# A change to a kernel

A Trainium2 kernel in Tile for eight cores. Each change is traced through the code before it is run; then its result is given, and at the end why.

## The inputs

From the reference program:

~~~python
D_MODEL = 1024
BATCH = 1
SEQ = 512
DEPTH = 2
D_FF = ((8 * D_MODEL // 3 + 127) // 128) * 128
D_CONV = D_MODEL
CONV_WIDTH = 31
CONV_GROUPS = 8
D_RNN = ((4 * D_MODEL // 3 + 127) // 128) * 128
RNN_BLOCKS = 16
RNN_BLOCK = D_RNN // RNN_BLOCKS
RNN_CONV_WIDTH = 4
RG_LRU_C = 8.0
LN_EPS = 1e-5
D_IN = 2 * D_CONV + 2 * D_RNN + 2 * D_MODEL
SPLITS = [D_CONV, 2 * D_CONV, 2 * D_CONV + D_RNN, 2 * D_CONV + 2 * D_RNN, 2 * D_CONV + 2 * D_RNN + D_MODEL]
DEEPNORM_ALPHA = (2 * DEPTH) ** 0.25
DEEPNORM_BETA = (8 * DEPTH) ** -0.25
kernel_name = "hybrid_conformer_conv_rglru_deepnorm"
~~~

The reference program's inputs, by name, type and shape, before any split over the cores:

~~~text
x: bfloat16 [1, 512, 1024]
ffn1_w_gu: bfloat16 [2, 1024, 5632]
ffn1_w_down: bfloat16 [2, 2816, 1024]
ln1_g: bfloat16 [2, 1024]
ln1_b: bfloat16 [2, 1024]
mix_w_in: bfloat16 [2, 1024, 6912]
mix_b_in: bfloat16 [2, 6912]
conv_dw_w: bfloat16 [2, 31, 1024]
conv_dw_b: bfloat16 [2, 1024]
conv_gn_g: bfloat16 [2, 1024]
conv_gn_b: bfloat16 [2, 1024]
conv_w_proj: bfloat16 [2, 1024, 1024]
rnn_conv_w: bfloat16 [2, 4, 1408]
rnn_conv_b: bfloat16 [2, 1408]
rnn_w_a: bfloat16 [2, 16, 88, 88]
rnn_b_a: bfloat16 [2, 1408]
rnn_w_x: bfloat16 [2, 16, 88, 88]
rnn_b_x: bfloat16 [2, 1408]
rnn_lambda: bfloat16 [2, 1408]
rnn_w_proj: bfloat16 [2, 1408, 1024]
mix_w_out: bfloat16 [2, 1024, 1024]
ln2_g: bfloat16 [2, 1024]
ln2_b: bfloat16 [2, 1024]
ffn2_w_gu: bfloat16 [2, 1024, 5632]
ffn2_w_down: bfloat16 [2, 2816, 1024]
ln3_g: bfloat16 [2, 1024]
ln3_b: bfloat16 [2, 1024]
~~~

## The kernel

This version passes the check below. Parts that the changes do not touch are left out, as marked.

~~~python
import concourse.bass as bass
from concourse import mybir
F32 = mybir.dt.float32
BF16 = mybir.dt.bfloat16
I32 = mybir.dt.int32
ACT = mybir.ActivationFunctionType
ALU = mybir.AluOpType
ET = mybir.EngineType
S = 512
D = 1024
FF = 352
RB = 88
L = 2
# ... lines 14 to 20 stand in the diff
GROUPS = [list(range(8))]
CWS = [192, 160, 160]
NCH = len(CWS)
OFF = [sum(CWS[:c]) for c in range(NCH)]
RWS = [w // 8 for w in CWS]
RMAX = max(RWS)
FFT = [(0, 128), (128, 128), (256, 96)]
CORES = ("core_a", "core_b", "hbm")
def input_shard_spec():
    return {
        "ffn1_w_down": (None, CORES, None),
        "ffn2_w_down": (None, CORES, None),
        "conv_dw_w": (None, None, CORES),
        "conv_dw_b": (None, CORES),
        "conv_gn_g": (None, CORES),
# ... lines 36 to 47 left out
class Scheduler:
    HAND_OVER = {"pe": 0.20, "act": 0.15, "dve": 0.12, "pool": 0.12}
    SETS = {"silu": (18,), "exp": (0, 6, 22), "tanh": (0, 2, 8, 10, 11, 12, 18), "sqrt": (3, 23), "softplus": (24,)}
# ... lines 51 to 57 left out
    def chain(self, key, deps, *ops, tail=0.0):
        assert key not in self.chains, key
        self.chains[key] = (list(deps), ops, tail)
    def load(self, behind, fn, costs):
        self.loads.append((list(behind), fn, costs))
    def ranks(self, rows):
        succ = {}
        for key, (deps, ops, tail) in self.chains.items():
            for d in deps:
                succ.setdefault(d, []).append(key)
        rank = {}
        def visit(k):
            if k not in rank:
                deps, _, tail = self.chains[k]
                ops = rows[k]
                own = tail
                for o in ops:
# ... lines 75 to 82 left out
    def plan(self, known, bias):
        chains = self.chains
        rows = {k: c[1][bias.get(("row", k), 0)] for k, c in chains.items()}
        succ, rank = self.ranks(rows)
        done = {}
        free = {"pe": 0.4, "act": 0.0, "dve": 0.0, "pool": 0.0}
# ... lines 89 to 91 left out
        heads, events = {}, []
        place = {k: i for i, k in enumerate(chains)}
        queue, next_piece = [], 0.0
        loads = [(set(b), i) for i, (b, fn, costs) in enumerate(self.loads)]
        def open_chain(k):
            heads[k] = [0, max([done[d] for d in chains[k][0]], default=0.0), [], rank[k]]
        def complete(k, at):
# ... lines 99 to 103 left out
            for n in list(loads):
                if n[0] <= done.keys():
                    loads.remove(n)
                    i = n[1]
                    events.append(("load", i))
# ... lines 109 to 120 left out
        for k, at in known.items():
            complete(k, at)
        last_pe = 0.0
        while heads or queue:
            best = None
            for k, (n, at, ends, rk) in heads.items():
                eng, cost, fn, opt = rows[k][n]
# ... lines 128 to 150 left out
            eng, _, fn, opt = rows[k][n]
# ... lines 152 to 182 left out
    def emit(self, events, issue, warm):
        for ev in events:
            if ev[0] == "op":
                fn, eng = ev[6:8]
# ... lines 187 to 196 left out
def c_act(n, psum=False, aps=0):
    return (0.05 if psum else 0.092) + 0.00083 * n + 0.095 * aps
def c_dve(n, fast=1):
    return (66 + n / fast) / 960.0
def kernel(tc, ins, outs):
    nc = tc.nc
    out = outs[0]
    te, ve, se, ge, sy = nc.tensor, nc.vector, nc.scalar, nc.gpsimd, nc.sync
# ... lines 205 to 211 left out
    ):
        def mm_(*a, **k):
            last["pe"] = te.matmul(*a, **k).ins
        def tr_(*a, **k):
            last["pe"] = te.transpose(*a, **k).ins
        def psum(dt=F32):
            return pp.tile([128, 512] if dt == F32 else [128, 1024], dt, tag="ps", bufs=Scheduler.BANKS, name="ps")
        pieces = []
        last = {}
        def piece(tag, cost, out, in_):
            pieces.append((tag, cost, out, in_))
        def issue(paced=True):
            tag, cost, o, i = pieces.pop(0)
            d = sy.dma_start(out=o, in_=i)
            if paced and "pe" in last:
                tc.add_manual_dep(d.ins, last["pe"].name, mybir.DependencyInfo(mybir.DependencyClass.Sync, mybir.DependencyReason.DATA), reason="pace")
# ... lines 228 to 232 left out
        for r in range(0, CWS[0], 128):
            n = min(128, CWS[0] - r)
            x0.append(cp.tile([n, D], BF16, name=f"x0{r}"))
            se.dma_start(out=x0[-1][:], in_=ins["x"][0, r:r + n, :])
        pid = sy.partition_id()
        xin = cp.tile([128, D], BF16, name="xin")
        def load_gu(name, l, tag, first=False):
# ... lines 240 to 242 left out
            w = ins[name + "_w_gu"]
            gs = w[l, :, bass.ds(pid * FF, FF)].rearrange("(k p) f -> p k f", p=128)
            us = w[l, :, bass.ds(pid * FF + 8 * FF, FF)].rearrange("(k p) f -> p k f", p=128)
            for dst, sr in ((g, gs), (u, us)):
                for k in range(0, NT, 2):
                    piece(tag, 0.55, dst[:, k:k + 2, :], sr[:, k:k + 2, :])
                if dst is g and k == NT - 2 and first:
                    for c in range(1, NCH):
                        piece("x", 0.12, xin[32 * c:32 * c + RWS[c], :], ins["x"][0, bass.ds(pid * RWS[c] + OFF[c], RWS[c]), :])
            return g, u, wt[:, 2 * NT * FF:].rearrange("p (k f) -> p k f", k=3)
        def load_d(name, l, tag, d):
            wd = ins[name + "_w_down"]
# ... lines 255 to 261 left out
        def load_mix(l):
            w = ins["mix_w_in"]
# ... lines 264 to 266 left out
            for i, (o, n) in enumerate(offs):
                sr = w[l, :, bass.ds(pid * n + o, n)].rearrange("(k p) f -> p k f", p=128)
                if i == 2:
                    t = B["wi2"]
# ... lines 271 to 276 left out
                m.append(t)
            wa = mw.tile([RB + 1, 2, RB], BF16, tag="wa", name="wa")
            piece(tag, 0.2, wa[0:RB], ins["rnn_w_a"][l].rearrange("b i j -> i b j"))
            piece(tag, 0.1, wa[RB:RB + 1].rearrange("o b j -> o (b j)"), ins["rnn_b_a"][l:l + 1])
            wx = mw.tile([RB + 1, 2, RB], BF16, tag="wx", name="wx")
            piece(tag, 0.2, wx[0:RB], ins["rnn_w_x"][l].rearrange("b i j -> i b j"))
            piece(tag, 0.1, wx[RB:RB + 1].rearrange("o b j -> o (b j)"), ins["rnn_b_x"][l:l + 1])
            tag = ("mixo", l)
            wc = mw.tile([128, NT, 128], BF16, tag="wc", name="wc")
            sr = ins["conv_w_proj"][l].rearrange("(k p) f -> p k f", p=128)
# ... lines 287 to 289 left out
            sr = ins["rnn_w_proj"][l].rearrange("(k p) f -> p k f", p=RB)
# ... lines 291 to 293 left out
            piece(tag, 0.75, wo[:], ins["mix_w_out"][l])
# ... lines 295 to 300 left out
        B = {}
        B["wi2"] = cp.tile([128, 3, NT, 128], BF16, name="wi2")
        ve.memset(B["wi2"][:, 0:2, :, RB:128], 0.0)
        ident = cp.tile([128, 128], BF16, name="ident")
        ge.memset(ident[:], 1.0)
        ge.affine_select(out=ident[:], in_=ident[:], compare_op=ALU.is_equal, fill=0.0, base=0,
                         pattern=[[-1, 128]], channel_multiplier=1)
        idle = cp.tile([128, 512], BF16, name="idle")
        ve.memset(idle[:], 0.0)
        idle_ps = pp.tile([128, 512], F32, tag="idle", name="idle_ps")
        def warm(n):
            for _ in range(n):
                mm_(idle_ps[:], idle[:, 0:128], idle[:], start=True, stop=True)
        ones_d = cp.tile([128, 128], BF16, name="ones_d")
        ve.memset(ones_d[:], 1.0 / D)
        ones_c = cp.tile([128, 128], BF16, name="ones_c")
        ve.memset(ones_c[:], 1.0 / 128)
        ident_a = cp.tile([128, 128], BF16, name="ident_a")
        eps_t = cp.tile([128, 1], F32, name="eps_t")
        ve.memset(eps_t[:], EPS)
        eps_r = cp.tile([128, 1], F32, name="eps_r")
        ve.memset(eps_r[:], EPS * 0.375 ** 2)
        rrt = []
        for i in range(NCH):
# ... lines 325 to 344 stand in the diff
        small_b += [(vb[68 + 4 * i:72 + 4 * i, :], lambda off=off: ins["mix_b_in"][:, off:off + 2048].rearrange(
            "l (g c) -> l g c", g=2)[:, :, bass.ds(pidg * 128, 128)]) for i, off in enumerate([0, 4864])]
        small_b += [(vr[16 + 4 * i:20 + 4 * i, :], lambda n=n: ins[n].rearrange("l (b p) -> (l b) p", p=RB))
                    for i, n in enumerate(["rnn_conv_b"])]
        small_b += [(vr[20:24, :], lambda: ins["rnn_b_a"].rearrange("l (b p) -> (l b) p", p=RB))]
        small_b += [(vr[24 + 4 * l:28 + 4 * l, :], lambda l=l: ins["mix_b_in"][l, 2048:2048 + 2816].rearrange(
            "(g c) -> g c", g=2)[:, bass.ds(pidg * 2 * RB, 2 * RB)].rearrange("g (b p) -> g b p", p=RB)) for l in range(L)]
        V = {}
        def prep_norms():
            pst = psum(BF16)
            tr_(pst[:, 0:96], va[:], ident[0:96, 0:96])
            lnv = cp.tile([128, 96], BF16, name="lnv")
            ve.tensor_copy(lnv[:], pst[:, 0:96])
            V["lnv"] = lnv
        def spread_norms():
            lnv = V["lnv"]
            lnf = cp.tile([128, 12, NT, RMAX], BF16, name="lnf")
            ge.tensor_copy(lnf[:].rearrange("p v t r -> p (v t) r"), lnv[:].unsqueeze(2).to_broadcast([128, 96, RMAX]))
            V["lnf"] = lnf
        def decay(n):
            if n == 0:
                V["pl"] = psum(BF16)
                tr_(V["pl"][0:RB, 0:4], vl[:], ident[0:4, 0:4])
            elif n == 1:
                V["spl"] = cp.tile([RB, 4], F32, name="spl")
                se.activation(V["spl"][:], V["pl"][0:RB, 0:4], ACT.Softplus, scale=-1.0)
            else:
                V["m4sp"] = cp.tile([RB, 4], F32, name="m4sp")
                ve.tensor_scalar(out=V["m4sp"][:], in0=V["spl"][:], scalar1=-4.0, scalar2=None, op0=ALU.mult)
        def prep_vectors(n):
            if n == 0:
# ... lines 376 to 387 stand in the diff
            elif n == 4:
                V["psb"] = psum()
                mm_(V["psb"][:, 0:2], ones_c[:], V["dwb"][:], start=True, stop=True)
            elif n == 5:
# ... lines 392 to 399 stand in the diff
        def scaled(e, out, in_, scalar):
            if e == "act":
# ... lines 402 to 412 stand in the diff
        sc = Scheduler()
        xT = {}
        xown = {}
        E = {}
        def tile(name, c, shape, dt=BF16, tag=None, bufs=1):
            t = ap.tile(shape, dt, tag=f"{tag or name}{c}", bufs=bufs, name=f"{name}{c}")
            E[name, c] = t
            return t
        def pe(n, fn, c=None, **opt):
            return ("pe", n, fn, opt)
        def act(cost, fn, **opt):
            return ("act", cost, fn, opt)
        def dve(cost, fn, **opt):
            return ("dve", cost, fn, opt)
        def both(c_d, c_a, fn, **opt):
            return ("dve/act", (c_d, c_a), fn, opt)
        def pool(cost, fn, **opt):
            return ("pool", cost, fn, opt)
        U = [w * 0.000513 for w in CWS]
        HOP = [0.0455 * r for r in RWS]
        def bank(name, c, dt=F32):
            E[name, c] = psum(dt)
            return E[name, c]
        def matmuls(name, c, n, blocks, free=False):
            cw = CWS[c]
            todo = [(a, k, cnt) for a, (wt, mv, cnt) in enumerate(blocks) for k in range(cnt)]
            ops = []
            for i in range(0, len(todo), 8):
                part = todo[i:i + 8]
                def fn(part=part, first=i == 0):
                    ps = bank(name, c) if first else E[name, c]
                    for a, k, cnt in part:
                        wt, mv, _ = blocks[a]
                        mm_(ps[0:n, a * cw:(a + 1) * cw], wt(k), mv(k), start=k == 0, stop=k == cnt - 1)
                ops.append(pe(len(part) * U[c], fn, bank=i == 0))
            return ops
        X = {}
        for c in range(NCH):
            X["rs", c] = cp.tile([128, 8, NT * RWS[c]], BF16, name=f"rs{c}")
            X["xg", c] = cp.tile([128, 8, NT, RWS[c]], BF16, name=f"xg{c}")
            X["cg", c] = cp.tile([128, 8, CWS[c]], BF16, name=f"cg{c}")
            X["hgg", c] = cp.tile([RB, 8, 2, CWS[c]], BF16, name=f"hgg{c}")
        slots = []
        def exchange(cost, send):
            def fire():
                dst, src, word = send()
                sem = slots.pop(0)
                inc = B["cc"].remote_dma_broadcast_einops(dst, src, remote_sem=sem, **word)
                B["cc"].wait_inc(sem, inc, acquire=[dst])
            return ("pool", 0.1, fire, {"dma": cost})
        def scatter(c):
            def send():
                E["rs", c] = X["rs", c]
                return X["rs", c][:], E["p", c][:].rearrange("p s t r -> p s (t r)"), {"rearrange": "R p S f -> S p R f"}
            return exchange(HOP[c], send)
        def gather(c, name, src, cost):
            def send():
# ... lines 470 to 473 left out
                return d, i, {"repeat": "R p f -> S p R f"}
# ... lines 475 to 480 left out
        def rsqrt(x, y, t, n):
            return [
                dve(c_dve(n, 2), lambda: ve.tensor_scalar(out=t().bitcast(I32), in0=x().bitcast(I32), scalar1=1, scalar2=None, op0=ALU.logical_shift_right)),
                dve(c_dve(n, 2), lambda: ve.tensor_scalar(out=y().bitcast(I32), in0=t().bitcast(I32), scalar1=-1.0, scalar2=float(0x5F3759DF), op0=ALU.mult, op1=ALU.add)),
                dve(c_dve(n), lambda: ve.tensor_tensor(t(), y(), y(), op=ALU.mult)),
                dve(c_dve(n), lambda: ve.tensor_tensor(t(), t(), x(), op=ALU.mult)),
                dve(c_dve(n), lambda: ve.scalar_tensor_tensor(out=t(), in0=t(), scalar=-10.0 / 3.0, in1=t(), op0=ALU.add, op1=ALU.mult)),
                dve(c_dve(n), lambda: ve.scalar_tensor_tensor(out=y(), in0=t(), scalar=5.0, in1=y(), op0=ALU.add, op1=ALU.mult)),
            ]
        def add_out(st, c, deps, lhs, rhs, scale, split):
# ... lines 491 to 494 left out
            for h in range(4):
                def mms(h=h):
                    if not begun:
                        begun.append(h)
                        start()
                    ps = bank(f"po{h}", c)
# ... lines 501 to 515 left out
        def add_norm(st, c, vi, l, final):
# ... lines 517 to 533 left out
            def zsum():
                ps = bank("zp", c)[:, 0:cw]
# ... lines 536 to 541 left out
            def stats():
                ps = bank("st", c)
# ... lines 544 to 550 left out
                ve.scalar_tensor_tensor(out=t[:], in0=A("st")[:, rw:2 * rw], scalar=EPS, in1=A("mq")[:], op0=ALU.add, op1=ALU.subtract)
                tile("lny", c, [128, rw], F32)
                tile("lnt", c, [128, rw], F32)
            def dd():
                t = tile("d", c, [128, NT, rw], F32, tag="gnt")
                ve.tensor_tensor(t[:], A("zz")[:, 0], A("st")[:, 0:rw].unsqueeze(1).to_broadcast([128, NT, rw]), op=ALU.subtract)
            def nn():
                t = tile("n", c, [128, NT, rw])
                ve.scalar_tensor_tensor(out=t[:], in0=A("d")[:], scalar=0.375, in1=A("lny")[:].unsqueeze(1).to_broadcast([128, NT, rw]),
                                        op0=ALU.mult, op1=ALU.mult)
            def gg():
                t = tile("ng", c, [128, NT, rw], tag="zz")
                ve.tensor_tensor(t[:], A("n")[:], V["lnf"][:, vi * 4 + l, :, 0:rw], op=ALU.mult)
            def oo():
                t = tile("xo", c, [128, NT, rw], bufs=2)
                ve.tensor_tensor(t[:], A("ng")[:], V["lnf"][:, vi * 4 + 2 + l, :, 0:rw], op=ALU.add)
                xown[c] = t
            sums = [
                [dve(c_dve(4 * cw, 2), s4), dve(c_dve(2 * cw, 2), s2), dve(c_dve(cw), s1), dve(c_dve(cw), zz), act(c_act(cw), zsq)],
                [pe(9 * U[c], zsum, bank=True), both(c_dve(cw), c_act(cw, True), zcopy), act(c_act(cw, True), lambda: zsq(True), dep=(2,), free=True)],
            ]
            ops = [pe(0.2, stats, bank=True), act(c_act(rw, True), mq), dve(c_dve(rw), var), dve(c_dve(cw), dd, dep=(3,), free=True)]
            def root():
                se.activation(A("lnt")[:], A("var")[:], ACT.Sqrt, scale=0.375 ** 2)
# ... lines 575 to 577 left out
            nw[0][3]["dep"] = (2,)
            rs = [act(c_act(rw), root, set="sqrt", dep=(2,)), dve(0.067 + 0.00626 * rw, recip)]
            norm = [dve(c_dve(cw), nn), dve(c_dve(cw, 2), gg), dve(c_dve(cw, 2), oo)]
            rows = [a + ops + r + norm for a in sums for r in (nw, rs)]
            if not final:
                sc.chain((st, "x", c), [(st, "rs", c), "ln"] + (["own"] if st == "f10" else []), *[r + [gather_x(c)] for r in rows])
                return (st, "x", c)
            def tr():
                ps = bank("yt", c, BF16)
                for t in range(NT):
                    tr_(ps[0:rw, t * 128:(t + 1) * 128], xown[c][:, t, :], ident[:])
                if "y" not in E:
                    E["y"] = ap.tile([128, D], BF16, tag="y", name="y")
            def y0():
                se.copy(E["y"][32 * c:32 * c + rw, 0:512], A("yt")[0:rw, 0:512])
            def y1():
                ve.tensor_copy(E["y"][32 * c:32 * c + rw, 512:1024], A("yt")[0:rw, 512:1024])
            def yg():
                d = E["yg"][32 * c:32 * c + rw]
                sem = slots.pop(0)
                inc = B["cc"].remote_dma_broadcast_einops(d, E["y"][32 * c:32 * c + rw], remote_sem=sem, repeat="R p f -> S p R f")
                B["cc"].wait_inc(sem, inc, acquire=[d])
                sy.dma_start(out=out[0, OFF[c]:OFF[c] + cw, :].rearrange("(r p) f -> p r f", p=rw), in_=d)
            ops = [pe(0.53, tr, bank=True), act(c_act(512, True), y0), dve(0.33, y1, dep=(2,), free=True), pool(0.1, yg, dma=HOP[c])]
            sc.chain((st, "x", c), [(st, "rs", c)], *[r + ops for r in rows], tail=3.5)
            return (st, "x", c)
        def add_ffn(st, l, which, vi, src, final=False):
# ... lines 605 to 611 left out
            for c in range(NCH):
                cw = CWS[c]
                for i, (f0, n) in enumerate(FFT):
                    def mv(k, c=c):
                        return xT[c](k)
                    ops = matmuls("fu%d" % i, c, n, [
                        (lambda k, f0=f0, n=n: w()[0][:, k, f0:f0 + n], mv, NT),
                        (lambda k, f0=f0, n=n: w()[1][:, k, f0:f0 + n], mv, NT)])
                    def silu(c=c, i=i, n=n, cw=cw):
                        t = tile("sg%d" % i, c, [128, cw], tag="ty%d" % (i % 2))
                        se.activation(t[0:n], E["fu%d" % i, c][0:n, 0:cw], ACT.Silu)
                    def mul(c=c, i=i, n=n, cw=cw):
# ... lines 624 to 626 left out
                        ve.tensor_tensor(E["h", c][0:n, i, :], E["sg%d" % i, c][0:n], E["fu%d" % i, c][0:n, cw:2 * cw], op=ALU.mult)
                    ops += [act(c_act(cw, True), silu, set="silu"), dve(c_dve(cw), mul, free=True)]
                    sc.chain((st, "u", c, i), [src[c], (name, l)] + ([(st, "u", c, i - 1)] if False else []), ops)
                add_out(st, c, [(st, "u", c, i) for i in range(3)],
                        lambda i, t: w()[2][0:FFT[i][1], i, t * 128:(t + 1) * 128],
                        lambda c=c: [E["h", c][0:FFT[i][1], i, :] for i in range(3)], 0.5, False)
                res.append(add_norm(st, c, vi, l, final))
            return res
        def bi(i, l):
            j = 68 + 4 * (i // 2) + 2 * l + i % 2
            return slice(j, j + 1)
        def add_mix(st, l, src):
            def wts():
                need(("mix", l))
                return mix_w[l]
# ... lines 642 to 654 stand in the diff
                    ve.tensor_copy(B["wi2"][:, 2].rearrange("p k (b f) -> p k b f", b=2), gate[:, :, :, 0:64])
                else:
                    ve.tensor_copy(B["wi2"][:, i - 1, :, 96:120], gate[:, :, i - 1, 64:RB])
            sc.chain((st, "wp"), [("mix", l)], [dve(0.4, lambda: pack(0)), dve(0.2, lambda: pack(1), dep=()), dve(0.2, lambda: pack(2), dep=())])
            res = []
            for c in range(NCH):
                cw = CWS[c]
                o = OFF[c]
                A = lambda name, c=c: E[name, c]
                mv = lambda k, c=c: xT[c](k)
                W = lambda i, a=0, n=128: (lambda k: wts()[0][i][:, k, a:a + n])
                back = lambda name: [(st, name, c - 1)] if c else []
                def tg(A=A, c=c, cw=cw):
                    t = tile("tg", c, [128, cw])
# ... lines 669 to 683 stand in the diff
                    else:
# ... lines 685 to 691 stand in the diff
                        se.activation(t[:], A("yb")[:], ACT.Square)
                    else:
                        ve.tensor_tensor(t[:], A("yb")[:], A("yb")[:], op=ALU.mult)
                def gst(A=A, c=c, cw=cw):
                    mm_(bank("gs", c)[:, 0:cw], ones_c[:], A("ysq")[:], start=True, stop=True)
                def vg(e, A=A, c=c, cw=cw):
                    t = tile("vg", c, [128, cw], F32)
                    biased(e, t[:], A("gs")[:, 0:cw], eps_t[:])
                    tile("gny", c, [128, cw], F32)
                    tile("gnt", c, [128, cw], F32)
                def root(A=A, c=c, cw=cw):
                    t = tile("vg", c, [128, cw], F32)
                    se.activation(t[:], A("gs")[:, 0:cw], ACT.Sqrt, scale=0.375 ** 2, bias=eps_r[:])
                def recip(A=A, c=c, cw=cw):
                    tile("gnt", c, [128, cw], F32)
                    t = tile("gny", c, [128, cw], F32)
                    ve.reciprocal(t[:], A("vg")[:])
                def yn(A=A):
                    ve.scalar_tensor_tensor(out=A("vg")[:], in0=A("yb")[:], scalar=0.375, in1=A("gny")[:], op0=ALU.mult, op1=ALU.mult)
                def ty(A=A, c=c, cw=cw):
                    t = tile("ty", c, [128, cw], F32, tag="ty0")
                    se.activation(t[:], A("vg")[:], ACT.Tanh, scale=V["hv"][:, 64 + l:65 + l], bias=V["hv"][:, 66 + l:67 + l])
                def yl(A=A):
                    ve.tensor_scalar(out=A("gny")[:], in0=A("vg")[:], scalar1=V["cv"][:, 64 + l:65 + l], scalar2=V["cv"][:, 66 + l:67 + l],
# ... lines 716 to 724 stand in the diff
                    [act(c_act(cw, True, 1), root, set="sqrt", free=True), dve(0.067 + 0.00626 * cw, recip)],
                ]
                norm = [dve(c_dve(cw), yn), act(c_act(cw, False, 2), ty, set="tanh"), dve(c_dve(cw), yl, dep=(2,)), dve(c_dve(cw), cs, dep=(1, 2))]
                sc.chain((st, "cv", c), [(st, "ci", c), (st, "dg", 7)] + back("ci"), *[ops + r + norm for r in rows])
                sc.chain((st, "cg", c), [(st, "cv", c)], [gather(c, "cg", lambda c=c: E["cs", c][:], HOP[c])])
                def rx(e, b, A=A, c=c, cw=cw, o=o, biased=biased):
                    biased(e, B["rbuf"][:, b, 3 + o:3 + o + cw], A("rx")[0:RB, b * cw:(b + 1) * cw], V["rv"][:, 24 + 4 * l + b:25 + 4 * l + b])
                def xt_(e, b, A=A, c=c, cw=cw, biased=biased):
                    if b == 0:
                        tile("xr", c, [RB, 2, cw], F32)
                    biased(e, A("xr")[64:RB, b, :], A("rx")[96:120, b * cw:(b + 1) * cw], V["rv"][64:RB, 26 + 4 * l + b:27 + 4 * l + b])
                P2 = lambda b: (lambda k: (wts(), B["wi2"][:, b, k, :])[1])
                db, ab = c_dve(cw), c_act(cw, True, 1)
                sc.chain((st, "rx", c), [src[c], (st, "wp"), "vec"] + back("rx"), matmuls("rx", c, 128, [(P2(0), mv, NT), (P2(1), mv, NT)]) + [
                    both(db, ab, lambda e, rx=rx: rx(e, 0)), both(db, ab, lambda e, rx=rx: rx(e, 1), dep=(2,)),
                    both(db, ab, lambda e, xt_=xt_: xt_(e, 0), dep=(3,)), both(db, ab, lambda e, xt_=xt_: xt_(e, 1), dep=(4,), free=True)])
                def xg_(e, b, A=A, c=c, cw=cw, biased=biased):
                    biased(e, A("xr")[0:64, b, :], A("rgp")[64 * b:64 * b + 64, 0:cw], V["rv"][0:64, 26 + 4 * l + b:27 + 4 * l + b])
                def g1(A=A, c=c, cw=cw):
                    t = tile("sq", c, [RB, 2, cw], F32)
                    ge.tensor_tensor(t[:], A("xr")[:], A("xr")[:], op=ALU.mult)
                def g2(A=A):
                    ge.tensor_scalar(out=A("sq")[:], in0=A("sq")[:], scalar1=GB, scalar2=1.0, op0=ALU.mult, op1=ALU.add)
                def g3(A=A):
                    ge.tensor_tensor(A("sq")[:], A("sq")[:], A("xr")[:], op=ALU.mult)
                def g4(A=A):
                    se.activation(A("sq")[:], A("sq")[:], ACT.Tanh, scale=GA)
                def g5(A=A):
                    ge.tensor_scalar(out=A("sq")[:], in0=A("sq")[:], scalar1=1.0, scalar2=1.0, op0=ALU.add, op1=ALU.mult)
                def g6(A=A, c=c, cw=cw):
                    t = tile("gl", c, [RB, 2, cw])
                    ge.tensor_tensor(t[:], A("sq")[:], A("xr")[:], op=ALU.mult)
                pt, ps_ = 0.11 + 0.0022 * cw * 2, 0.15 + 0.00083 * cw * 2
                sc.chain((st, "rg", c), [(st, "rx", c)], matmuls("rgp", c, 128, [(P2(2), mv, NT)]) + [
                    both(c_dve(cw), c_act(cw, True, 1), lambda e, xg_=xg_: xg_(e, 0)), both(c_dve(cw), c_act(cw, True, 1), lambda e, xg_=xg_: xg_(e, 1), dep=(2,), free=True),
                    pool(pt, g1), pool(ps_, g2), pool(pt, g3), act(c_act(2 * cw), g4, set="tanh"), pool(ps_, g5), pool(pt, g6)])
                def rc(A=A, c=c, cw=cw, o=o):
                    ps = bank("rc", c)
                    for b in range(2):
                        for k in range(KR):
                            mm_(ps[0:RB, b * cw:(b + 1) * cw], B["dr"][:, k, b, :], B["rbuf"][:, b, o + k:o + k + cw], start=k == 0, stop=k == KR - 1)
                def rr(e, b, A=A, c=c, cw=cw, biased=biased):
                    E["rr", c] = rrt[c][:, :, 0:cw]
                    biased(e, E["rr", c][0:RB, b, :], A("rc")[0:RB, b * cw:(b + 1) * cw], V["rv"][:, 16 + 2 * l + b:17 + 2 * l + b])
                def rcv(b, k, A=A, c=c, cw=cw, o=o):
# ... lines 770 to 773 left out
                    x, w, a = B["rbuf"][:, b, o + k:o + k + cw], V["rv"][:, j:j + 1], A("rca")[:, b, :]
                    if k == 0:
                        ve.tensor_scalar(out=a, in0=x, scalar1=w, scalar2=V["rv"][:, 16 + 2 * l + b:17 + 2 * l + b], op0=ALU.mult, op1=ALU.add)
                    else:
                        ve.scalar_tensor_tensor(out=A("rr")[0:RB, b, :] if k == KR - 1 else a, in0=x, scalar=w, in1=a, op0=ALU.mult, op1=ALU.add)
                def gate(j, A=A, c=c, cw=cw):
                    ps = bank("ga%d" % j, c)
                    for b in range(2):
                        mm_(ps[0:RB, b * cw:(b + 1) * cw], wts()[1 + j][:, b, :], A("rr")[0:RB + 1, b, :], start=True, stop=True)
                def th(j, A=A, c=c, cw=cw):
                    t = tile("ta" if j == 0 else "tx", c, [RB, 2, cw], F32)
                    se.activation(t[:], A("ga%d" % j)[0:RB, 0:2 * cw].rearrange("p (b r) -> p b r", b=2), ACT.Tanh, scale=0.5)
                def lg(A=A, c=c, cw=cw):
                    ve.scalar_tensor_tensor(out=A("ta")[:], in0=A("ta")[:], scalar=1.0,
                                            in1=V["m4sp"][:, 2 * l:2 * l + 2].unsqueeze(2).to_broadcast([RB, 2, cw]), op0=ALU.add, op1=ALU.mult)
                def ea(A=A, c=c, cw=cw):
                    t = tile("aa", c, [RB, 2, cw], F32)
                    se.activation(t[:], A("ta")[:], ACT.Exp)
                def tz(A=A, c=c, cw=cw):
                    t = tile("tz", c, [RB, 2, cw], F32)
                    se.activation(t[:], A("ta")[:], ACT.Tanh)
                def a2(A=A):
                    se.activation(A("ta")[:], A("aa")[:], ACT.Square)
                def vv(A=A):
                    ve.scalar_tensor_tensor(out=A("tz")[:], in0=A("ta")[:], scalar=1.0, in1=A("tz")[:], op0=ALU.add, op1=ALU.mult)
                def sr(A=A):
                    se.activation(A("tz")[:], A("tz")[:], ACT.Sqrt, scale=-0.25)
                def gx(A=A):
                    ve.scalar_tensor_tensor(out=A("tx")[:], in0=A("tx")[:], scalar=1.0, in1=A("rr")[0:RB], op0=ALU.add, op1=ALU.mult)
                def ux(A=A):
                    ve.tensor_tensor(A("tx")[:], A("tx")[:], A("tz")[:], op=ALU.mult)
                w2 = 2 * cw
                rows = [
                    [pe(8 * U[c], rc, bank=True),
                     both(c_dve(cw), c_act(cw, True, 1), lambda e, rr=rr: rr(e, 0)), both(c_dve(cw), c_act(cw, True, 1), lambda e, rr=rr: rr(e, 1), dep=(2,), free=True)],
                    [dve(c_dve(cw), lambda rcv=rcv, b=b, k=k: rcv(b, k), dep=(2,)) for k in range(KR) for b in range(2)],
                ]
                ops = [
                    pe(2 * U[c], lambda gate=gate: gate(0), bank=True, dep=(1, 2)), pe(2 * U[c], lambda gate=gate: gate(1), bank=True),
                    act(c_act(w2, True), lambda th=th: th(0), set="tanh", dep=(2,), free=True),
                    dve(c_dve(w2), lg), act(c_act(w2), ea, set="exp"), act(c_act(w2), tz, set="tanh", dep=(2,)),
                    act(c_act(w2), a2, dep=(2,)), act(c_act(w2, True), lambda th=th: th(1), set="tanh", dep=(5,), free=True),
                    dve(c_dve(w2), vv, dep=(2, 3)), act(c_act(w2), sr, set="sqrt"), dve(c_dve(w2), gx, dep=(3,)), dve(c_dve(w2), ux, dep=(1, 2))]
                sc.chain((st, "rc", c), [(st, "rx", c), (st, "dg", 7), "decay"], *[r + ops for r in rows])
                def scan(b, A=A, c=c, cw=cw):
# ... lines 819 to 821 left out
                    ve.tensor_tensor_scan(A("hh")[:, b, :], A("aa")[:, b, :], A("tx")[:, b, :], init, ALU.mult, ALU.add)
                def hg(A=A, c=c, cw=cw):
                    t = tile("hg", c, [RB, 2, cw])
                    ve.tensor_tensor(t[:], A("gl")[:], A("hh")[:], op=ALU.mult)
                sc.chain((st, "sn", c), [(st, "rc", c)] + back("sn"), [dve(c_dve(2 * cw) + 0.04, lambda scan=scan: scan(0)), dve(c_dve(2 * cw) + 0.04, lambda scan=scan: scan(1), dep=())])
                sc.chain((st, "hg", c), [(st, "sn", c), (st, "rg", c)], [dve(c_dve(w2), hg), gather(c, "hgg", lambda c=c: E["hg", c][:], 0.0626 * RWS[c])])
                def tcr(b, A=A, c=c, cw=cw):
                    if b == 0:
                        tile("tcr", c, [128, 2, cw])
                    se.activation(A("tcr")[:, b, :], A("mg")[:, b * cw:(b + 1) * cw], ACT.Tanh, scale=0.5, bias=V["hv"][:, bi(2 + b, l)])
                sc.chain((st, "mg", c), [src[c], ("mix", l), "vec"], matmuls("mg", c, 128, [(W(4), mv, NT), (W(5), mv, NT)]) + [
                    act(c_act(cw, True, 1), lambda tcr=tcr: tcr(0), set="tanh"), act(c_act(cw, True, 1), lambda tcr=tcr: tcr(1), set="tanh", dep=(2,), free=True)])
# ... lines 834 to 836 left out
                def m1(A=A, c=c, cw=cw):
                    t = tile("m1", c, [128, 2, cw], F32, tag="sq")
                    ve.scalar_tensor_tensor(out=t[:], in0=A("tcr")[:], scalar=1.0, in1=A("mp")[:, 0:2 * cw].rearrange("p (b r) -> p b r", b=2),
                                            op0=ALU.add, op1=ALU.mult)
                def mm(A=A, c=c, cw=cw):
                    t = tile("mm", c, [128, cw])
                    ve.tensor_tensor(t[:], A("m1")[:, 0, :], A("m1")[:, 1, :], op=ALU.add)
                sc.chain((st, "mp", c), [(st, "cg", c), (st, "hg", c), (st, "mg", c), ("mixo", l)], matmuls("mp", c, 128, [
                    (lambda k: wout(3)[:, k, :], lambda k, c=c: E["cg", c][:, k, :], 8),
                    (lambda k: wout(4)[:, k, :], lambda k, c=c: E["hgg", c][:, k // 2, k % 2, :], 16)]) + [
                    dve(c_dve(w2), m1, free=True), dve(c_dve(cw), mm)])
                add_out(st, c, [(st, "mp", c)], lambda i, t: wout(5)[:, t * 128:(t + 1) * 128], lambda c=c: [E["mm", c][:]], 0.25, True)
                res.append(add_norm(st, c, 1, l, False))
            return res
        first = ap.tile([128, NT, CWS[0]], BF16, name="first")
        def tr0(h):
            ps = bank(f"x{h}", 0, BF16)
            for k in range(4):
                for i, t in enumerate(x0):
                    n = t.shape[0]
                    o = k * CWS[0] + 128 * i
                    tr_(ps[:, o:o + n], t[:, (4 * h + k) * 128:(4 * h + k + 1) * 128], ident[0:n, 0:n])
        def ev0(h):
            src = E[f"x{h}", 0][:, 0:4 * CWS[0]].rearrange("p (k r) -> p k r", k=4)
            if h == 0:
                se.copy(first[:, 0:4, :], src)
# ... lines 863 to 868 left out
        sc.chain(("xt", 0), ["x0"], [
            pe(0.44 * len(x0), lambda: tr0(0), bank=True), pe(0.44 * len(x0), lambda: tr0(1), bank=True),
            act(c_act(4 * CWS[0], True), lambda: ev0(0), dep=(2,), free=True), dve(c_dve(4 * CWS[0], 2), lambda: ev0(1), dep=(2,), free=True)])
        sc.chain("own", [("xt", 0)], [dve(0.12, own0)])
        for c in range(1, NCH):
            cw, rw = CWS[c], RWS[c]
            def trx(c=c, rw=rw):
                q = slice(32 * c, 32 * c + rw)
                ps = bank("xp", c, BF16)
                for k in range(NT):
                    tr_(ps[:, k * rw:(k + 1) * rw], xin[q, k * 128:(k + 1) * 128], ident[q, q])
            def ev(c=c, cw=cw, rw=rw):
                xown[c] = tile("xo", c, [128, NT, rw], bufs=2)
                ve.tensor_copy(xown[c][:].rearrange("p t r -> p (t r)"), E["xp", c][:, 0:cw])
            sc.chain(("xt", c), ["x%d" % c], [pe(0.25, trx, bank=True), dve(c_dve(cw, 2), ev, free=True), gather_x(c)])
        def small(o, i):
            return lambda: ge.dma_start(out=o, in_=i())
        pre = ["start"]
        sc.chain("va", pre, [pool(0.5, small(*x), dep=()) for x in small_a], tail=2.0)
# ... lines 888 to 896 stand in the diff
        sc.chain("al", [], [dve(0.1, lambda: ve.tensor_scalar(out=ident_a[:], in0=ident[:], scalar1=ALPHA, scalar2=None, op0=ALU.mult))])
        src = [("xt", c) for c in range(NCH)]
        for l in range(L):
            src = add_ffn(f"f1{l}", l, 1, 0, src)
            src = add_mix(f"m{l}", l, src)
            src = add_ffn(f"f2{l}", l, 2, 2, src, final=l == L - 1)
        known = {"start": 3.4, ("ffn1", 0): 4.6, "x0": 3.3 + 0.3 * (len(x0) - 1)}
        known.update({f"x{c}": 6.0 + 0.3 * c for c in range(1, NCH)})
        bias = {}
        ffn_costs = [0.53] * 8 + [0.78, 0.78, 0.6]
        def load(behind, table, key, fn, *a):
            def f():
                table[key] = fn(*a)
            if fn is load_ffn:
# ... lines 911 to 914 left out
            sc.load(behind, f, costs)
        def outs_of(st):
            return [(st, "rs", c) for c in range(NCH)]
# ... lines 918 to 922 left out
        end, events = sc.plan(known, bias)
        print("PLAN", end)
        last_sent = max(i for i, ev in enumerate(events) if ev[0] == "op" and ev[1][:2] == (f"f2{L - 1}", "rs"))
        count = sum(ev[0] == "op" and "dma" in ev[8] for ev in events) - NCH
        with tc.collective(replica_groups=GROUPS, shared_outs=[t[:] for t in X.values()], sems=count) as cc:
            slots += cc.sems
            B["cc"] = cc
            sc.emit(events[:last_sent + 1], issue, warm)
        E["yg"] = wp.tile([128, 8, D], BF16, tag="w", name="yg")
        with tc.collective(replica_groups=GROUPS, shared_outs=[E["yg"][32 * c:32 * c + RWS[c]] for c in range(NCH)], sems=NCH) as cc:
            slots += cc.sems
            B["cc"] = cc
            sc.emit(events[last_sent + 1:], issue, warm)
~~~

## The check

Each version is built for the chip and then run in the instruction-level simulator with its race detector on. The run must end, and the outputs must be finite and agree with the reference within bounds. A version can fail by a data race, a semaphore race, a deadlock, NaN or inf, wrong values, a read of memory that it has not written, or a refusal by the build. The simulator fills memory that was never written with NaN and refuses most reads of bytes that still belong to an earlier tile. Tile gives a tile its slot at its first write; tiles of one tag take their slots in the order in which the code first writes them, while other ready work may be reordered; a deadlock over slots is found when the kernel is built. The race detector takes semaphore waits and drains, with what follows from them, as order. Queue order serves between TensorE's matmuls and transposes, except in the row-tile case below; on another engine it does not order a compute instruction's write after an earlier compute instruction's read, whatever the distance. It also counts as data races, when nothing orders them, two engines on one PSUM bank and 32-partition quadrant, reads included; two matmuls from different row tiles of one tiling mode into one bank and quadrant; and two Pool instructions in which different Q7 cores both read or both write the same 16 partitions, the cores being counted from each operand's start partition. A wait on an engine's compute instruction covers its earlier compute instructions. Most reads of SBUF or PSUM bytes last written under another tensor's name are refused, padding included.

## Change 1, to the kernel above

~~~diff
--- before.py
+++ after.py
@@ -14,7 +14,7 @@
 NT = 8
 KC = 31
 KR = 4
-NP = KC - 1
+NP = KC // 2
 EPS = 1e-5
 ALPHA = 4.0 ** 0.25
 GA, GB = 0.7978845608028654, 0.044715
@@ -325,20 +325,24 @@
             t = cp.tile([96, 2, CWS[i]], BF16, name=f"rr{i}")
             ge.memset(t[64:96], 1.0)
             rrt.append(t)
-        B["cbuf"] = cp.tile([128, NP + S], BF16, name="cbuf")
-        ve.memset(B["cbuf"][:, 0:NP], 0.0)
+        B["cbuf"] = cp.tile([128, 2, NP + S // 2], BF16, name="cbuf")
+        ve.memset(B["cbuf"][:, :, 0:NP], 0.0)
         B["rbuf"] = cp.tile([RB, 2, 3 + S], BF16, name="rbuf")
         ve.memset(B["rbuf"][:, :, 0:3], 0.0)
         pidg = ge.partition_id()
         pidv = ve.partition_id()
         va = cp.tile([96, 128], BF16, name="va")
         vb = cp.tile([76, 128], BF16, name="vb")
+        vw = cp.tile([64, 2, 2, 64], BF16, name="vw")
+        ve.memset(vb[0:64, :], 0.0)
+        ve.memset(vw[:], 0.0)
         vr = cp.tile([32, RB], BF16, name="vr")
         vl = cp.tile([4, RB], BF16, name="vl")
         small_a = [(va[i * 16:(i + 1) * 16, :], lambda n=n: ins[n].rearrange("l (t p) -> (l t) p", p=128))
                    for i, n in enumerate(["ln1_g", "ln1_b", "ln2_g", "ln2_b", "ln3_g", "ln3_b"])]
-        small_b = [(vb[0:62, :], lambda: ins["conv_dw_w"].rearrange("l k p -> (l k) p")),
-                   (vb[62:64, :], lambda: ins["conv_dw_b"][:, :]),
+        small_b = [(vw[32 * l + 1 - f:32 * l + 32 - f, :, f, :], lambda l=l: ins["conv_dw_w"][l].rearrange("k (g p) -> k g p", g=2))
+                   for l in range(L) for f in range(2)]
+        small_b += [(vb[62:64, :], lambda: ins["conv_dw_b"][:, :]),
                    (vb[64:66, :], lambda: ins["conv_gn_g"][:, :]),
                    (vb[66:68, :], lambda: ins["conv_gn_b"][:, :]),
                    (vr[0:16, :], lambda: ins["rnn_conv_w"].rearrange("l k (b p) -> (l k b) p", p=RB))]
@@ -376,12 +380,16 @@
                 V["pv"] = psum(BF16)
                 tr_(V["pv"][:, 128:128 + 76], vb[:], ident[0:76, 0:76])
                 tr_(V["pv"][0:RB, 256:288], vr[:], ident[0:32, 0:32])
+                for g in range(2):
+                    tr_(V["pv"][:, 320 + 64 * g:384 + 64 * g], vw[:, g].rearrange("q f p -> q (f p)"), ident[0:64, 0:64])
             elif n == 1:
                 V["cv"] = cp.tile([128, 76], F32, name="cv")
                 ve.tensor_copy(V["cv"][:], V["pv"][:, 128:204])
             elif n == 2:
                 V["rv"] = cp.tile([RB, 32], F32, name="rv")
                 ve.tensor_copy(V["rv"][:], V["pv"][0:RB, 256:288])
+                V["wq"] = cp.tile([128, 2, 2, 32], BF16, name="wq")
+                ve.tensor_copy(V["wq"][:].rearrange("p g l q -> p (g l q)"), V["pv"][:, 320:448])
             elif n == 3:
                 V["dwb"] = cp.tile([128, 2], BF16, name="dwb")
                 ve.tensor_copy(V["dwb"][:], V["cv"][:, 62:64])
@@ -392,8 +400,14 @@
                 V["hv"] = cp.tile([128, 76], F32, name="hv")
                 ve.tensor_scalar(out=V["hv"][:], in0=V["cv"][:], scalar1=0.5, scalar2=None, op0=ALU.mult)
             elif n == 6:
-                V["cen"] = cp.tile([128, 128], BF16, name="cen")
-                ve.tensor_scalar(out=V["cen"][:], in0=ident[:], scalar1=-1.0 / 128, scalar2=0.5, op0=ALU.add, op1=ALU.mult)
+                V["cen"] = cp.tile([128, 2, 128], BF16, name="cen")
+                V["two"] = cp.tile([128, 64], BF16, name="two")
+                ve.memset(V["cen"][:], -0.5 / 128)
+                for f in range(2):
+                    q = slice(64 * f, 64 * f + 64)
+                    ve.tensor_copy(V["two"][q], ident[q, q])
+                    for g in range(2):
+                        ve.tensor_scalar(out=V["cen"][q, g, 64 * g:64 * g + 64], in0=ident[q, q], scalar1=-1.0 / 128, scalar2=0.5, op0=ALU.add, op1=ALU.mult)
             else:
                 V["cdb"] = cp.tile([128, 2], F32, name="cdb")
                 ve.tensor_tensor(V["cdb"][:], V["cv"][:, 62:64], V["psb"][:, 0:2], op=ALU.subtract)
@@ -402,11 +416,13 @@
                 se.activation(out, in_, ACT.Identity, scale=scalar)
             else:
                 ve.tensor_scalar(out=out, in0=in_, scalar1=scalar, scalar2=1.0, op0=ALU.mult, op1=ALU.mult)
-        def build_dg(e, l, k):
-            if k == 0:
-                B["dg"] = cp.tile([128, KC, 128], BF16, tag="dg", name="dg")
+        def build_dg(eng, l, part):
+            if part == 0:
+                B["dg"] = cp.tile([128, 2, 32, 64], BF16, tag="dg", name="dg")
                 B["dr"] = cp.tile([RB, KR, 2, RB], BF16, tag="dr", name="dr")
-            scaled(e, B["dg"][:, k, :], V["cen"][:], V["cv"][:, l * KC + k:l * KC + k + 1])
+            g, q = part // 4, slice(8 * (part % 4), 8 * (part % 4) + 8)
+            eng.tensor_tensor(B["dg"][:, g, q, :], V["two"][:].unsqueeze(1).to_broadcast([128, 8, 64]),
+                              V["wq"][:, g, l, q].unsqueeze(2).to_broadcast([128, 8, 64]), op=ALU.mult)
         def build_dr(e, l, k, b):
             j = (l * KR + k) * 2 + b
             scaled(e, B["dr"][:, k, b, :], ident[0:RB, 0:RB], V["rv"][:, j:j + 1])
@@ -642,13 +658,10 @@
             prev = [] if l == 0 else [(f"m{l - 1}", "cv", NCH - 1), (f"m{l - 1}", "rc", NCH - 1)]
             for part in range(8):
                 deps = ["vec"] + prev + ([(st, "dg", part - 1)] if part else [])
-                def ops(part=part):
-                    o = []
-                    for k in range(part * 4, min(part * 4 + 4, KC)):
-                        o.append(both(0.17, 0.30, lambda e, k=k: build_dg(e, l, k), dep=()))
-                    o.append(both(0.16, 0.26, lambda e: build_dr(e, l, part // 2, part % 2), dep=()))
-                    return o
-                sc.chain((st, "dg", part), deps, ops())
+                rows = [[e(t, lambda part=part, eng=eng: build_dg(eng, l, part), dep=()),
+                         both(0.16, 0.26, lambda e, part=part: build_dr(e, l, part // 2, part % 2), dep=())]
+                        for e, t, eng in ((dve, 0.61, ve), (pool, 1.25, ge))]
+                sc.chain((st, "dg", part), deps, *rows)
             def pack(i):
                 gate = wts()[0][3].rearrange("p k (b f) -> p k b f", b=2)
                 if i == 0:
@@ -669,15 +682,30 @@
                     se.activation(t[:], A("ci")[:, cw:2 * cw], ACT.Tanh, scale=0.5, bias=V["hv"][:, bi(1, l)])
                 def tg1(A=A):
                     ge.tensor_scalar(out=A("tg")[:], in0=A("tg")[:], scalar1=1.0, scalar2=1.0, op0=ALU.add, op1=ALU.mult)
-                def cin(A=A, c=c, cw=cw, o=o):
-                    ve.scalar_tensor_tensor(out=B["cbuf"][:, NP + o:NP + o + cw], in0=A("ci")[:, 0:cw], scalar=V["cv"][:, bi(0, l)],
-                                            in1=A("tg")[:], op0=ALU.add, op1=ALU.mult)
+                def cin(g, f, A=A, c=c, cw=cw, o=o):
+                    q = slice(64 * g, 64 * g + 64)
+                    b = bi(0, l)
+                    ve.scalar_tensor_tensor(out=B["cbuf"][64 * f:64 * f + 64, g, NP + o // 2:NP + (o + cw) // 2],
+                                            in0=A("ci")[q, 0:cw].rearrange("p (m f) -> p f m", f=2)[:, f], scalar=V["cv"][q, b],
+                                            in1=A("tg")[q].rearrange("p (m f) -> p f m", f=2)[:, f], op0=ALU.add, op1=ALU.mult)
                 sc.chain((st, "ci", c), [src[c], ("mix", l), "vec"] + back("ci"), matmuls("ci", c, 128, [(W(0), mv, NT), (W(1), mv, NT)]) + [
-                    act(c_act(cw, True, 1), tg, set="tanh"), pool(0.28, tg1), dve(c_dve(cw), cin, free=True)])
-                def taps(ks, A=A, c=c, cw=cw, o=o):
-                    ps = bank("cv", c) if ks[0] == 0 else A("cv")
-                    for k in ks:
-                        mm_(ps[:, 0:cw], B["dg"][:, k, :], B["cbuf"][:, o + k:o + k + cw], start=k == 0, stop=k == KC - 1)
+                    act(c_act(cw, True, 1), tg, set="tanh"), pool(0.28, tg1)] + [
+                    dve(c_dve(cw // 2), lambda cin=cin, j=j: cin(j // 2, j % 2), dep=(1 + j,), free=j == 3) for j in range(4)])
+                def taps(j, A=A, c=c, cw=cw, o=o):
+                    ps = bank("cv", c) if j == 0 else A("cv")
+                    g, hw = j // 2, cw // 2
+                    for k in range(8 * (j % 2), 8 * (j % 2) + 8):
+                        mm_(ps[:, g * hw:(g + 1) * hw], B["dg"][:, g, 2 * k:2 * k + 2, :].rearrange("p a b -> p (a b)"),
+                            B["cbuf"][:, g, o // 2 + k:o // 2 + k + hw], start=k == 0, stop=k == KC // 2)
+                def yc(e, A=A, c=c, cw=cw):
+                    t = tile("yc", c, [128, 2, cw // 2])
+                    (se.copy if e == "act" else ve.tensor_copy)(t[:].rearrange("p g m -> p (g m)"), A("cv")[:, 0:cw])
+                def center(A=A, c=c, cw=cw):
+                    ps, hw = bank("cc", c), cw // 2
+                    for f in range(2):
+                        q = slice(64 - 64 * f, 128 - 64 * f)
+                        for g in range(2):
+                            mm_(ps[:, f * hw:(f + 1) * hw], V["cen"][q, g, :], A("yc")[q, g, :], start=g == 0, stop=g == 1)
                 def biased(e, out, in_, bias):
                     if e == "act":
                         se.activation(out, in_, ACT.Identity, bias=bias)
@@ -685,7 +713,7 @@
                         ve.tensor_scalar(out=out, in0=in_, scalar1=bias, scalar2=None, op0=ALU.add)
                 def yb(e, A=A, c=c, cw=cw):
                     t = tile("yb", c, [128, cw])
-                    biased(e, t[:], A("cv")[:, 0:cw], V["cdb"][:, l:l + 1])
+                    biased(e, t[:], A("cc")[:, 0:cw], V["cdb"][:, l:l + 1])
                 def ysq(e, A=A, c=c, cw=cw):
                     t = tile("ysq", c, [128, cw], tag="tg")
                     if e == "act":
@@ -716,9 +744,11 @@
                                      op0=ALU.mult, op1=ALU.add)
                 def cs(A=A, c=c, cw=cw):
                     t = tile("cs", c, [128, cw])
-                    ve.scalar_tensor_tensor(out=t[:], in0=A("ty")[:], scalar=1.0, in1=A("gny")[:], op0=ALU.add, op1=ALU.mult)
+                    h = lambda a: a.rearrange("p (f m) -> p f m", f=2)
+                    ve.scalar_tensor_tensor(out=t[:].rearrange("p (m f) -> p f m", f=2), in0=h(A("ty")[:]), scalar=1.0, in1=h(A("gny")[:]), op0=ALU.add, op1=ALU.mult)
                 f = lambda name, c=c: (lambda: E[name, c][:])
-                ops = [pe(len(ks) * U[c], lambda ks=ks, taps=taps: taps(ks), bank=ks[0] == 0) for ks in [range(a, min(a + 8, KC)) for a in range(0, KC, 8)]]
+                ops = [pe(8 * U[c] / 2, lambda j=j, taps=taps: taps(j), bank=j == 0) for j in range(4)]
+                ops += [both(c_dve(cw), c_act(cw, True), yc, free=True), pe(2 * U[c], center, bank=True)]
                 ops += [both(c_dve(cw), c_act(cw, True, 1), yb, free=True), both(c_dve(cw, 2), c_act(cw), ysq), pe(U[c], gst, bank=True)]
                 rows = [
                     [both(c_dve(cw), c_act(cw, True, 1), vg, free=True)] + rsqrt(f("vg"), f("gny"), f("gnt"), cw),
@@ -888,9 +918,9 @@
         sc.chain("vb", pre + ["va"], [pool(0.5, small(*x), dep=()) for x in small_b], tail=2.0)
         sc.chain("ln", ["va"], [pe(0.1, prep_norms), pool(2.05, spread_norms)], tail=0.2)
         sc.chain("vec", ["vb"], [
-            pe(0.12, lambda: prep_vectors(0), bank=True), dve(0.15, lambda: prep_vectors(1)), dve(0.1, lambda: prep_vectors(2), dep=(2,), free=True),
+            pe(0.12, lambda: prep_vectors(0), bank=True), dve(0.15, lambda: prep_vectors(1)), dve(0.25, lambda: prep_vectors(2), dep=(2,), free=True),
             dve(0.07, lambda: prep_vectors(3), dep=(2,)), pe(0.05, lambda: prep_vectors(4), bank=True), dve(0.1, lambda: prep_vectors(5), dep=(4,)),
-            dve(0.17, lambda: prep_vectors(6), dep=()), dve(0.07, lambda: prep_vectors(7), dep=(3,), free=True)])
+            dve(0.8, lambda: prep_vectors(6), dep=()), dve(0.07, lambda: prep_vectors(7), dep=(3,), free=True)])
         sc.chain("sp", ["start"], [
             pool(0.5, small(vl[:], lambda: ins["rnn_lambda"].rearrange("l (b p) -> (l b) p", p=RB)))], tail=2.0)
         sc.chain("decay", ["sp"], [pe(0.1, lambda: decay(0), bank=True), act(0.25, lambda: decay(1), set="softplus", free=True), dve(0.1, lambda: decay(2))])
~~~

### Trace

1. Diff in order.
- `NP` goes from 30 to 15.
- `cbuf` becomes [128, 2, 15+256]; its first 15 columns are zeroed. New `vw` [64,2,2,64] is zeroed and filled by four DMAs; `vb[0:64]` is zeroed, since the tap weights no longer land there.
- `prep_vectors`: two more transposes into bank `pv`; new `wq`, `two`, and a `cen` of [128,2,128].
- `build_dg` makes `dg` [128,2,32,64] by broadcast products on VectorE or Pool; the `dg` chain gets two rows.
- `cin` becomes four half-partition writes. `taps` runs 4×8 matmuls of half width. New `yc` evacuates bank `cv`; new `center` multiplies it by `cen` into bank `cc`.
- `yb` reads `cc`; `cs` interleaves; costs change.

2. Do the weights land where the taps expect them? `vw[32 * l + 1 - f:32 * l + 32 - f, :, f, :]` is 31 rows. For l=0, f=0 it is rows 1..31; f=1 rows 0..30; l=1, f=0 rows 33..63. The source "k g p" is [31,2,64], matching the destination. Row 0 for f=0 and row 31 for f=1 keep zero from `ve.memset(vw[:], 0.0)`. Transposing `vw[:, g]` as [64, 128] gives partition 64f+p, column 32l+q. So `wq[64f+p, g, l, q]` = w[q-1+f] of channel 64g+p, zero outside 0..30. The columns 320..447 of `pv` lie inside its 1024 and beyond 256..287. Every byte of `vw` is written before the transpose, and memset, DMA and transpose share one tile that Tile tracks.

3. Is `vb` fully written? Rows 0..63 come from memset, 62..63 again by DMA, 64..75 by the other entries. `cv[:,0:62]` is then zero, and apart from the scaling of the whole of `cv` into `hv`, the printed reads of `cv` use 62 and up. Closed.

4. Is the convolution the same sum? `cin(g, f)` stores channel 64g+p at time 2m+f in partition 64f+p, plane g, column 15+m. For c=1, o=192 and cw=160, it writes 111..190; chunk 2 (o=352) writes 191..270, the last column. The tap for k reads column o/2+k+m, which is time o+2m+2k-30+f. The stationary `dg[:, g, 2k:2k+2, :]` has columns (a,p) with q=2k+a, hence tap index 2k+a-1+f. Output time is input time + 30 - tap = o+2m+1-a. Thus output partitions 0..63 hold odd times and 64..127 even ones. First k=0 reads from column o/2; last k=15 reads up to o/2+15+hw-1 (270 for chunk 2, in bounds). Stop at `KC // 2` = 15 fits `j` odd with k 8..15. The arithmetic agrees.

5. Accumulation in bank `cv`: g=0 runs k=0..15 to completion over columns 0..hw-1 before g=1 starts with `start` over hw..2hw-1. The Trainium skill's PSUM page says a starting matmul clears bits and not data, so the finished g=0 sums survive. All of these have K=128, one row tile. Closed.

6. Are the new VectorE and Pool operands legal? `cin` has one PSUM tensor, `ci[q]`, and one SBUF tensor, `tg[q]`, with an SBUF scalar at the same start partition. At most one PSUM tensor, and no pair of SBUF tensors in different quadrants. `two[q]` copies `ident[q, q]` in place of partitions; `cen` diagonal blocks overwrite a memset by the same engine on a tracked tile. `build_dg` on Pool takes SBUF operands that all start at partition 0, so each core keeps its own 16 partitions. `dg` is 8192 bytes against 7936, a small growth; `yc` adds a few hundred bytes per chunk.

7. Does `center` read the right halves? `q = slice(64 - 64 * f, 128 - 64 * f)`: f=0 takes partitions 64..127, the even times, and f=1 takes 0..63, the odd ones. `cen[q, g, :]` is 0.5(I-1/128) with the identity at columns 64g.., so summing over g restores 128 centred channels. Values are right, and `cs` re-interleaves "p (f m)" into "p (m f)" properly.

8. Which parts of the array does `center` use? The trips for c=0, hw=96, all into `ps = bank("cc", c)`, one bank:
- f=0, g=0: operands on partitions 64..127, columns 0..95, start.
- f=0, g=1: partitions 64..127, columns 0..95, stop.
- f=1, g=0: partitions 0..63, columns 96..191, start.
- f=1, g=1: partitions 0..63, columns 96..191, stop.

Each contraction has 64 rows. The Trainium skill's TensorE page derives the row position from where the operands start in SBUF, so the first pair sits in the row tile at 64 and the second in the row tile at 0, both with 64 rows. Each output is `ps[:, ...]`, 128 partitions, so all four quadrants of the same 2 KiB bank.

9. Is anything placed between the second and third matmul? They are emitted back to back in one function by `mm_`, both on TensorE; no evacuation or semaphore lies between. Disjoint columns do not help: the PSUM page says different row tiles may not access one bank at the same time and leaves the synchronising to software, with collisions or silently wrong sums measured. Between these two matmuls Tile supplies queue order only, which does not serve across row tiles of one tiling mode in one bank and quadrant. The stated check counts precisely this pair.

10. Do other new matmuls have the fault? The `vw` transposes start at partition 0 with K=64, next to a 76-row and a 32-row one, also starting at 0; no second row tile of one mode appears there. `trx` uses one slice per chunk and its own bank tile. So only `center` is affected, in every chunk and layer.

11. Could something stop earlier? Nothing found for the build: shapes match, the 64-row operands start at 64 or 0, and `yc` is written whole before `center`. The `Scheduler` lines for slots and rows are partly left out, so no deadlock can be argued from them. The remaining changes hold. The forecast is a data race in `center`, f=0 against f=1 in bank `cc`, met on every schedule as the pair is adjacent and unordered.

Verdict before the run: it fails with a data race (chance of passing: 6 in 100).

### Result

The version failed with a data race.

~~~text
concourse.bass_interp.WorkerRaceCondition: Worker process crashed during simulation: 1 (exit code 1), 3 (exit code 1)
Worker 1 raised bass_rust.PsumBankConflict: PSUM bank conflict (core 0): PE WRITE(ps_946) and the earlier PE WRITE(ps_946) both use PSUM bank 2, partitions 0-31, and nothing orders them: the earlier instruction is PE instruction #858 and engine PE is only synchronized with PE instructions through #838. PSUM collision: two Tensor Engine matmuls from different row tiles (stationary operands at SBUF partitions 64 and 0, tiling mode 64x128) write the same PSUM bank quadrant (partitions 0-127 and 0-127) without ordering. The PE array runs different row tiles of one tiling mode concurrently; on trn2 [cut]
Prior Instruction I-948 :  PE Matmult out=[dt.float32@ps_946_set:[[512, 128], [1, 96]]] in=[dt.bfloat16@yc0_944_set+12384:[[192, 64], [1, 96]], dt.bfloat16@cen_525_set+16512:[[256, 64], [1, 128]]] start_tensor_calc=False stop_tensor_calc=True tile_size=(64, 128) tile_position=(64, 0) ldweights=False  layer=timed_kernel
Current Instruction I-949 :  PE Matmult out=[dt.float32@ps_946_set+96:[[512, 128], [1, 96]]] in=[dt.bfloat16@yc0_944_set:[[192, 64], [1, 96]], dt.bfloat16@cen_525_set:[[256, 64], [1, 128]]] start_tensor_calc=True stop_tensor_calc=False tile_size=(64, 128) tile_position=(0, 0) ldweights=False  layer=timed_kernel
Prior Instruction Traceback:
File "kernel.py", line 960, in kernel
sc.emit(events[:last_sent + 1], issue, warm)
File "kernel.py", line 190, in emit
fn()
File "kernel.py", line 708, in center
mm_(ps[:, f * hw:(f + 1) * hw], V["cen"][q, g, :], A("yc")[q, g, :], start=g == 0, stop=g == 1)
File "kernel.py", line 214, in mm_
last["pe"] = te.matmul(*a, **k).ins
~~~

## Trying a fix

Steps 8 and 9 of the trace found this: I-948 (`tile_position=(64, 0)`) and I-949 (`tile_position=(0, 0)`), mode 64x128, are `center`'s second and third matmuls into `ps_946`. A repair needs one row tile: zero rows in `cen` allow 128-row contractions without another bank.

~~~diff
--- before.py
+++ after.py
@@ -401,12 +401,13 @@
                 ve.tensor_scalar(out=V["hv"][:], in0=V["cv"][:], scalar1=0.5, scalar2=None, op0=ALU.mult)
             elif n == 6:
-                V["cen"] = cp.tile([128, 2, 128], BF16, name="cen")
+                V["cen"] = cp.tile([128, 2, 2, 128], BF16, name="cen")
                 V["two"] = cp.tile([128, 64], BF16, name="two")
-                ve.memset(V["cen"][:], -0.5 / 128)
+                ve.memset(V["cen"][:], 0.0)
                 for f in range(2):
                     q = slice(64 * f, 64 * f + 64)
                     ve.tensor_copy(V["two"][q], ident[q, q])
+                    ve.memset(V["cen"][q, f], -0.5 / 128)
                     for g in range(2):
-                        ve.tensor_scalar(out=V["cen"][q, g, 64 * g:64 * g + 64], in0=ident[q, q], scalar1=-1.0 / 128, scalar2=0.5, op0=ALU.add, op1=ALU.mult)
+                        ve.tensor_scalar(out=V["cen"][q, f, g, 64 * g:64 * g + 64], in0=ident[q, q], scalar1=-1.0 / 128, scalar2=0.5, op0=ALU.add, op1=ALU.mult)
             else:
                 V["cdb"] = cp.tile([128, 2], F32, name="cdb")
@@ -704,7 +705,6 @@
                     ps, hw = bank("cc", c), cw // 2
                     for f in range(2):
-                        q = slice(64 - 64 * f, 128 - 64 * f)
                         for g in range(2):
-                            mm_(ps[:, f * hw:(f + 1) * hw], V["cen"][q, g, :], A("yc")[q, g, :], start=g == 0, stop=g == 1)
+                            mm_(ps[:, f * hw:(f + 1) * hw], V["cen"][:, 1 - f, g, :], A("yc")[:, g, :], start=g == 0, stop=g == 1)
                 def biased(e, out, in_, bias):
                     if e == "act":
~~~

All four matmuls of `center` now contract 128 partitions from partition 0, so queue order serves. Plane `1 - f` is zero on the unwanted half, and `yc` is written whole and finite, so the values stay. The `cen` tile grows from 512 to 1024 bytes per partition; the total space rests partly on left-out lines. A fault later in the layer, hidden until now, is the other risk, and both look small. Chance of passing: 86 in 100.

The patched version passed the check.

The pass confirms that the race is gone, and that the values and the larger `cen` hold in the check; the patched version was not run on a chip. The patch cures the fault and adds no wait between the matmuls of `center`. It gives up the 64-row contractions of `center`: half the rows now multiply zeros. "A repair needs one row tile" is too strong, since a PSUM bank for each row tile would also separate the writes.

## Why change 1 failed

The rule that decides the case stands in the Trainium skill's PSUM page: different row tiles may not access one bank at the same time, and software must order them.

Before the change the centring was folded into `dg` through the [128, 128] `cen`. The taps contracted all 128 partitions, so these lines had one row tile and queue order was enough.

The hazard is real on a chip: the PSUM page records error 1004 or silently wrong sums for such writes in one bank and quadrant.

The trace in hindsight. The forecast was right, by the real cause. Steps 8 and 9 decided it, and they hold.

Step 11 noted that `Scheduler` lines are left out and rightly claimed nothing from them. The patched version keeps the tap indexing, the half-partition `cin` writes, `vw`, `wq` and the `cs` interleave; its pass shows that these parts hold in the simulator and that its build found no deadlock over slots.

To carry over. When a matmul's contraction is cut to a partition slice that varies between calls, work out each operand's start partition, and check that matmuls from different row tiles of one tiling mode do not write the same PSUM bank and quadrant without a wait or an explicit drain between them, even at disjoint columns.
